# A change to a kernel

A Trainium2 kernel in Tile. Each change is traced through the code before it is run; then its result is given, and at the end why.

## The inputs

From the reference program:

~~~python
D_MODEL = 2048
BATCH = 1
SEQ = 256
DEPTH = 1
ATT_HEADS = 8
ATT_KV_HEADS = 2
HEAD_DIM = 128
IDX_HEADS = 8
IDX_DIM = 64
TOPK_MAX = 256
Q_BLOCK = 128
ROPE_THETA = 10000.0
ATT_SCALE = HEAD_DIM ** -0.5
IDX_SCALE = (IDX_HEADS * IDX_DIM) ** -0.5
HG_HEADS = 8
HG_KEY_DIM = 128
HG_VAL_DIM = 128
HG_CHUNK = 64
N_GROUPS = 4
EXPERTS_PER_GROUP = 8
N_EXPERTS = N_GROUPS * EXPERTS_PER_GROUP
EXPERT_FF = D_MODEL // 4
EPS = 1e-6
IN_SPLITS = (ATT_HEADS * HEAD_DIM, ATT_KV_HEADS * HEAD_DIM, ATT_KV_HEADS * HEAD_DIM,
             IDX_HEADS * IDX_DIM, IDX_DIM, IDX_HEADS,
             HG_HEADS * HG_KEY_DIM, HG_HEADS * HG_KEY_DIM, HG_HEADS * HG_VAL_DIM, HG_HEADS * HG_VAL_DIM,
             D_MODEL, D_MODEL)
IN_WIDTH = sum(IN_SPLITS)
kernel_name = 'hybrid_dsa_hgrn2_hmoe_block'
_first_inputs = setup_inputs
_narrow_inputs = setup_inputs
~~~

The reference program's inputs, by name, type and shape:

~~~text
x: float32 [1, 256, 2048]
c: float32 [1, 2048]
positions: int32 [1, 256]
w_ada: float32 [1, 2048, 12288]
b_ada: float32 [1, 12288]
g_norm1: float32 [1, 2048]
w_in: float32 [1, 2048, 10312]
g_head: float32 [1, 8, 128]
hg_lower_bounds: float32 [2, 1024]
w_attn_up: float32 [1, 1024, 2048]
w_hgrn_up: float32 [1, 1024, 2048]
w_out: float32 [1, 2048, 2048]
g_norm2: float32 [1, 2048]
w_router_group: float32 [1, 2048, 4]
b_router_group: float32 [1, 4]
w_router_expert: float32 [1, 2048, 32]
b_router_expert: float32 [1, 32]
w_exp_gate: float32 [1, 32, 2048, 512]
w_exp_up: float32 [1, 32, 2048, 512]
w_exp_down: float32 [1, 32, 512, 2048]
g_final: float32 [2048]
~~~

## The kernel

This version passes the check below. Parts that the changes do not touch are left out, as marked.

~~~python
from contextlib import ExitStack
import numpy as np
import concourse.bass as bass
from concourse import mybir
F32 = mybir.dt.float32
F32R = mybir.dt.float32r
I32 = mybir.dt.int32
AF = mybir.ActivationFunctionType
OP = mybir.AluOpType
AX = mybir.AxisListType
PSUM = bass.MemoryType.PSUM
D = 2048
S = 256
KT = D // 128
EPS = 1e-6
ATT_SCALE = 128 ** -0.5
IDX_SCALE = 512 ** -0.5
TOPK = 64
NEG = -1.0e30
LOWEST = -3.0e38
TAKEN = -3.3e38
C_HQ, C_HF, C_HI, C_HOG, C_GA, C_GH = 2120, 3144, 4168, 5192, 6216, 8264
N_EXP, CAP, FF = 32, 64, 512
R2 = 6
def _two_pi():
    parts, rest = [], 2 * np.pi
    for _ in range(2):
        m, e = np.frexp(rest)
        p = float(np.ldexp(np.floor(m * 4096), e - 12))
        parts.append(p)
        rest -= p
    return parts + [float(np.float32(rest))]
TWO_PI = _two_pi()
K_ID, K_IOTA, K_KEEP = 0, 128, 192
K_U, K_V, K_SU, K_NC, K_INV, K_CH, K_N = 192, 320, 448, 576, 704, 800, 802
def constants():
    k = np.zeros((128, K_N), np.float32)
    i = np.arange(128)
    same = (i[:, None] // 64) == (i[None, :] // 64)
    k[:, K_ID:K_ID + 128] = np.eye(128)
    k[:, K_U:K_U + 128] = same & (i[:, None] <= i[None, :])
    k[:, K_V:K_V + 128] = same & (i[:, None] > i[None, :])
    k[:, K_SU:K_SU + 128] = i[:, None] < i[None, :]
    k[:, K_NC:K_NC + 128] = i[None, :] > i[:, None]
    for c0, dim in ((K_INV, 128), (K_INV + 64, 64)):
        k[:, c0:c0 + dim // 2] = np.power(np.float32(10000.0), -np.arange(0, dim, 2, dtype=np.float32) / np.float32(dim))
    k[:, K_IOTA:K_IOTA + 64] = np.arange(64)
    k[:, K_CH] = i < 64
    k[:, K_CH + 1] = i >= 64
    return k
class Block:
    def __init__(self, nc, tc, a, tap=None):
        self.nc, self.tc, self.a = nc, tc, a
        self.tap = tap or (lambda name, ap: None)
        with ExitStack() as ctx:
            self.ctx = ctx
            self.cst = ctx.enter_context(tc.tile_pool(name="cst", bufs=1))
            self.big = ctx.enter_context(tc.tile_pool(name="big", bufs=1))
            self.psum = ctx.enter_context(tc.tile_pool(name="ps", bufs=1, space=PSUM))
            self.n = 0
            self.sec = "a"
            with tc.tile_pool(name="dense", bufs=1, reuse_waits="tile") as self.dn:
                self.prepare()
                self.router_weights()
                self.first_columns()
                self.side = [self.attention(), self.hgrn()]
                self.middle_columns()
                self.merge()
                self.project()
            with tc.tile_pool(name="moe", bufs=1, reuse_waits="tile") as self.moe:
                self.experts()
    def name(self, s):
        self.n += 1
        return f"{self.sec}_{s}{self.n}"
    def t8(self, shape, dt=F32):
        return self.big.tile(shape, dt, name=self.name("t8"), tag="t8", bufs=8)
    def t2(self, shape, dt=F32, tag="t2"):
        return self.dn.tile(shape, dt, name=self.name("t2"), tag=tag, bufs=25)
    def t1(self, shape, dt=F32):
        return self.dn.tile(shape, dt, name=self.name("t1"), tag="t1", bufs=6)
    def sm(self, shape, dt=F32):
        n = int(np.prod(shape[1:]))
        return self.dn.tile(shape, dt, name=self.name("sm"), tag="sm" if n <= 32 else "smm", bufs=40 if n <= 32 else 8)
    def keep(self, shape, dt=F32):
        return self.cst.tile(shape, dt, name=self.name("c"))
    def keepd(self, shape, dt=F32):
        return self.dn.tile(shape, dt, name=self.name("d"))
    def step(self, n=1):
        sec = self.sec
        for _ in range(n):
            while self.side:
                try:
                    next(self.side[0])
                    break
                except StopIteration:
                    self.side.pop(0)
        self.sec = sec
    def acc(self):
        return self.psum.tile([128, 512], F32, name=self.name("acc"), tag="acc", bufs=4)
    def misc(self):
        return self.psum.tile([128, 512], F32, name=self.name("ps"), tag="misc", bufs=3)
    def adabank(self):
        return self.psum.tile([128, 512], F32, name=self.name("ada"), tag="ada", bufs=1)
    def unit(self, src, shape):
        t = self.big.tile(shape, F32, name=self.name("u"), tag="ring", bufs=4)
        self.nc.sync.dma_start(t, src)
        return t
    def rsqrt(self, v, n):
        nc = self.nc
        sh = self.sm([128, 32], I32)
        nc.vector.tensor_scalar(sh[:, :n], v.bitcast(I32), 1, None, op0=OP.logical_shift_right)
        yi = self.sm([128, 32], I32)
        nc.vector.tensor_scalar(yi[:, :n], sh[:, :n], -1.0, float(0x5F3759DF), op0=OP.mult, op1=OP.add)
        y = yi.bitcast(F32)[:, :n]
        t = self.sm([128, 32])
        for _ in range(3):
            if n <= 2:
                for i in range(n):
                    nc.vector.scalar_tensor_tensor(t[:, i:i + 1], y[:, i:i + 1], v[:, i:i + 1], y[:, i:i + 1],
                                                   op0=OP.mult, op1=OP.mult)
            else:
                nc.vector.tensor_mul(t[:, :n], y, y)
                nc.vector.tensor_mul(t[:, :n], t[:, :n], v)
            nc.vector.tensor_scalar(t[:, :n], t[:, :n], -0.5, 1.5, op0=OP.mult, op1=OP.add)
            nc.vector.tensor_mul(y, y, t[:, :n])
        return y
    def mean_eps(self, ss, n):
        v = self.sm([128, 32])
        self.nc.vector.tensor_scalar(v[:, :ss.shape[-1]], ss, 1.0 / n, EPS, op0=OP.mult, op1=OP.add)
        return v[:, :ss.shape[-1]]
    def split_psum(self, ps, hi, lo, scale=1.0):
        nc = self.nc
        nc.scalar.activation(hi, ps, AF.Copy, scale=scale)
        if scale == 1.0:
            nc.vector.tensor_sub(lo, ps, hi.bitcast(F32))
        else:
            nc.vector.scalar_tensor_tensor(lo, ps, scale, hi.bitcast(F32), op0=OP.mult, op1=OP.subtract)
    def split_w(self, raw, n):
        nc = self.nc
        hi = self.dn.tile([128, 2, n], F32R, name=self.name("wr"), tag="wr", bufs=3)
        lo = self.dn.tile([128, 2, n], F32R, name=self.name("wl"), tag="wl", bufs=3)
        nc.scalar.activation(hi, raw, AF.Copy)
        nc.vector.tensor_sub(lo, raw, hi.bitcast(F32))
        return hi, lo
    def product(self, src, nk, c0, n, left, ps):
        nc = self.nc
        v = src.rearrange("(j p) c -> p j c", p=128)
        for u in range(nk // 4):
            raw = self.unit(v[:, 4 * u:4 * u + 4, c0:c0 + n], [128, 4, n])
            for q in range(2):
                hi, lo = self.split_w(raw[:, 2 * q:2 * q + 2, :], n)
                for jj in range(2):
                    j = 4 * u + 2 * q + jj
                    for t in range(2):
                        lr, ll = left(j, t)
                        self.three(ps[t][:, :n], lr, ll, hi[:, jj, :], lo[:, jj, :], j == 0, j == nk - 1)
            self.next_ada()
            self.step()
    def three(self, out, lr, ll, hi, lo, start, stop):
        mm = self.nc.tensor.matmul
        mm(out, lr, hi, start=start, stop=False)
        mm(out, lr, lo, start=False, stop=False)
        mm(out, ll, hi, start=False, stop=stop)
    def prepare(self):
# ... lines 165 to 169 left out
        crow = self.dn.tile([16, 128], F32, name="crow")
        nc.sync.dma_start(crow, a["c"].rearrange("o (r f) -> (o r) f", f=128))
        nc.sync.dma_start(k, a["consts"][:, 0:K_KEEP])
        rows = self.dn.tile([128, 128], F32, name="rows")
# ... lines 174 to 177 left out
        for t in range(2):
            x = self.t8([128, D])
            (nc.sync, nc.scalar)[t].dma_start(x, a["x"][0, t * 128:(t + 1) * 128, :])
            self.xt.append(x)
        q.dma_start(kd, a["consts"][:, K_KEEP:])
        grow = self.dn.tile([16, 128], F32, name="grow")
# ... lines 184 to 186 left out
        self.U, self.V, self.SU, self.NC = [kd[:, i - K_KEEP:i - K_KEEP + 128] for i in (K_U, K_V, K_SU, K_NC)]
# ... lines 188 to 195 left out
        ps = self.misc()
# ... lines 197 to 202 left out
        self.ca = ca
        self.mod = {n: self.keep([128, 16]) for n in ("sc2", "sh2", "gt1", "gt2")}
        self.ada_i = 0
        cpad = self.keepd([128, 16, 32])
# ... lines 207 to 210 left out
        ps = self.misc()
# ... lines 212 to 216 left out
        nc.vector.tensor_scalar(self.bsc[:, 16:], cols[:, 64:80], 1.0, None, op0=OP.add)
        self.yT = [self.t8([128, 8, 256]) for _ in range(2)]
        s1 = self.sm([128, 2])
        for t in range(2):
# ... lines 221 to 235 left out
        ps = self.misc()
# ... lines 237 to 254 left out
        ps = self.misc()
# ... lines 256 to 259 left out
    def ada_turn(self, ps):
        nc = self.nc
        part = self.t2([128, 512])
        nc.scalar.activation(part, ps, AF.Copy)
        tp = self.misc()
        for i in range(4):
            nc.tensor.transpose(tp[:, i * 128:(i + 1) * 128], part[:, i * 128:(i + 1) * 128], self.ident)
        return tp.rearrange("p (i c r) -> p i c r", i=4, c=4)
    def next_ada(self):
# ... lines 269 to 271 left out
        self.ada_i += 1
        name, base = (("sc2", 64), ("sh2", 48), ("gt1", 32), ("gt2", 80))[part]
        if j == 0:
            self.ada_ps = self.adabank()
# ... lines 276 to 279 left out
        if j == KT - 1:
            v = self.ada_turn(self.ada_ps)
            add = self.bsc[:, 16:32] if name == "sc2" else self.cols[:, base:base + 16]
            out = self.mod[name].rearrange("p (c i) -> p i c", c=4)
            self.nc.vector.tensor_add(out, v[:, :, :, 0], add.rearrange("p (c i) -> p i c", c=4))
    def first_columns(self):
# ... lines 286 to 288 left out
        va = a["w_ada"][0].rearrange("(j p) c -> p j c", p=128)
        self.hr = [self.t8([128, 8, 256], F32R) for _ in range(2)]
        self.hl = [self.t8([128, 8, 256], F32R) for _ in range(2)]
        self.zi = [self.dn.tile([128, 584], F32, name=self.name("zi"), tag="zi", bufs=2) for _ in range(2)]
        cols = [(0, 512), (512, 512), (1024, 512), (1536, 292), (1828, 292), (2120, 512), (2632, 512)]
# ... lines 294 to 310 left out
        for g in range(4):
            ps = bank[g]
            v = self.ada_turn(ps)[:, :, :, 0]
            G = self.sm([128, 4, 2])
# ... lines 315 to 321 left out
            for i in range(4):
# ... lines 323 to 325 left out
                nc.vector.tensor_scalar(h, self.yT[j // 8][:, j % 8, :], G[:, i, 0:1], G[:, i, 1:2], op0=OP.mult, op1=OP.add)
                nc.scalar.activation(hr, h, AF.Copy)
                nc.vector.tensor_sub(hl, h, hr.bitcast(F32))
            for c, (c0, n) in enumerate(cols):
# ... lines 330 to 338 left out
                for t in range(2):
                    if g == 0:
                        if n == 512:
                            z[t][c] = self.t2([128, 512])
                        else:
                            z[t][c] = self.zi[t][:, c0 - 1536:c0 - 1536 + n]
                        nc.scalar.activation(z[t][c], acc[t][:, :n], AF.Copy)
                    else:
                        nc.vector.tensor_add(z[t][c], z[t][c], acc[t][:, :n])
# ... lines 348 to 357 left out
    def left_h(self, j, t):
        s = slice(t * 128, (t + 1) * 128)
        return self.hr[j // 8][:, j % 8, s], self.hl[j // 8][:, j % 8, s]
# ... lines 361 to 400 left out
    def attention(self):
# ... lines 402 to 416 left out
        for t in range(2):
# ... lines 418 to 422 left out
            nc.tensor.transpose(ps[:, :128], ik2, self.ident)
            nc.scalar.activation(ikT[:, t * 128:(t + 1) * 128], ps[:, :128], AF.Copy)
        for t in range(2):
            self.rope(self.ziq[t], 8, 32, t, 64)
# ... lines 427 to 429 left out
            q = self.t2([128, 512])
            nc.scalar.activation(q, ps, AF.Copy)
            iqT.append(q)
            yield
# ... lines 434 to 467 left out
        for t in range(2):
            self.rope(self.zkv[t][:, 0:256], 2, 64, t, 0)
            ps = self.misc()
            for g in range(2):
                nc.tensor.transpose(ps[:, g * 128:(g + 1) * 128], self.zkv[t][:, g * 128:(g + 1) * 128], self.ident)
            nc.scalar.activation(kT[:, :, t * 128:(t + 1) * 128], ps[:, :256].rearrange("p (g s) -> p g s", g=2), AF.Copy)
            yield
            self.sec = "att"
        self.yaT = [self.t8([128, 8, 256], F32R) for _ in range(2)]
        for t in range(2):
            nk = 128 * (t + 1)
            for g in range(2):
# ... lines 480 to 484 left out
                qT = self.t2([128, 512])
                nc.scalar.activation(qT, ps, AF.Copy)
                P = []
                for i2 in range(2):
# ... lines 489 to 495 left out
                    L = self.t2([128, 2, 256])
# ... lines 497 to 511 left out
                for b in range(t + 1):
# ... lines 513 to 515 left out
                    pT = self.t2([128, 512])
                    nc.scalar.activation(pT, ps, AF.Copy)
                    nc.tensor.matmul(out, self.zkv[b][:, 256 + g * 128:256 + (g + 1) * 128], pT, start=b == 0, stop=b == t)
                s = slice(t * 128, (t + 1) * 128)
# ... lines 520 to 524 left out
    def dense_columns(self, c0):
        ps = [self.acc(), self.acc()]
        self.product(self.a["w_in"][0], KT, c0, 512, self.left_h, ps)
        return ps
    def gate2(self, dst, ps, tmp):
        self.nc.scalar.activation(tmp, ps, AF.Tanh, scale=0.5)
        self.nc.vector.scalar_tensor_tensor(dst, tmp, 1.0, ps, op0=OP.add, op1=OP.mult)
    def middle_columns(self):
# ... lines 533 to 537 left out
        for hh in range(2):
            AB = []
            for i in range(2):
                ps = self.misc()
                self.spread(self.lbc[:, 8 * i + 4 * hh:8 * i + 4 * hh + 4], ps)
                x = self.t2([128, 512])
                nc.scalar.activation(x, ps, AF.Copy)
                AB.append(x)
            A, B = AB
# ... lines 547 to 554 left out
            for t in range(2):
                v = self.t2([128, 512])
                nc.scalar.activation(v, ps[t], AF.Copy)
                self.v[t][hh] = v
        self.hog_columns()
# ... lines 560 to 576 left out
    def heads(self, x):
        return x.rearrange("p (h d) -> p h d", d=128)
    def hgrn(self):
# ... lines 580 to 584 left out
        for i in range(2):
            m = self.t2([128, 4, 128])
            nc.gpsimd.memset(m, 0.0)
            attm.append(m)
        self.yhT = [self.t8([128, 8, 256], F32R) for _ in range(2)]
        state = [None, None]
        late = []
        for hh in range(2):
            for t in range(2):
# ... lines 594 to 616 left out
                T = []
                for src in (qd, kd):
                    ps = self.misc()
                    for h in range(4):
                        nc.tensor.transpose(ps[:, h * 128:(h + 1) * 128], src[:, h * 128:(h + 1) * 128], self.ident)
                    d = self.t2([128, 4, 128])
                    nc.scalar.activation(d, self.heads(ps), AF.Copy)
                    T.append(d)
                qdT, kdT = T
                ps = self.misc()
                for h in range(4):
                    mm(ps[:, h * 128:(h + 1) * 128], kdT[:, h, :], qdT[:, h, :], start=True, stop=True)
                am = attm[hh]
                nc.vector.copy_predicated(am, keepm[:, None, :].to_broadcast([128, 4, 128]), self.heads(ps))
                yield
                self.sec = "hgrn"
                o = self.misc()
                for h in range(4):
                    mm(o[:, h * 128:(h + 1) * 128], am[:, h, :], v[:, h * 128:(h + 1) * 128], start=h == 0,
                       stop=False, skip_group_check=True)
                for c in range(2):
                    rows = slice(64 * c, 64 * c + 64)
                    st = state[hh]
                    if st is not None:
                        for h in range(4):
                            mm(o[rows, h * 128:(h + 1) * 128], qdT[:, h, rows], st[:, h, :], start=False, stop=True,
                               skip_group_check=True)
                    if t == 1 and c == 1:
                        break
                    up = self.misc()
                    for h in range(4):
                        mm(up[:, h * 128:(h + 1) * 128], ke[rows, h * 128:(h + 1) * 128], v[rows, h * 128:(h + 1) * 128],
                           start=True, stop=True)
                    new = self.t2([128, 4, 128])
                    if st is None:
                        nc.vector.tensor_copy(new, self.heads(up))
                    else:
                        for h in range(4):
                            nc.vector.scalar_tensor_tensor(new[:, h, :], st[:, h, :], dec[:, h, c:c + 1],
                                                           up[:, h * 128:(h + 1) * 128], op0=OP.mult, op1=OP.add)
                    state[hh] = new
                yield
                self.sec = "hgrn"
                on = self.t2([128, 4, 128])
                nc.scalar.activation(on, self.heads(o), AF.Copy)
                s2 = self.t2([128, 4, 128])
                nc.vector.tensor_mul(s2, on, on)
                ss = self.sm([128, 4])
                nc.vector.tensor_reduce(ss, s2, axis=AX.X, op=OP.add)
                r = self.rsqrt(self.mean_eps(ss, 128), 4)
                late.append((t, hh, on, r))
                yield
        for t, hh, on, r in late:
            while self.og[t][hh] is None:
                yield
            self.sec = "hgo"
            for h in range(4):
                nc.vector.scalar_tensor_tensor(on[:, h, :], on[:, h, :], r[:, h:h + 1],
                                               self.og[t][hh][:, h * 128:(h + 1) * 128], op0=OP.mult, op1=OP.mult)
            ps = self.misc()
            for h in range(4):
                nc.tensor.transpose(ps[:, h * 128:(h + 1) * 128], on[:, h, :], self.ident)
            s = slice(t * 128, (t + 1) * 128)
            self.split_psum(self.heads(ps), self.yhT[0][:, 4 * hh:4 * hh + 4, s], self.yhT[1][:, 4 * hh:4 * hh + 4, s])
            yield
        self.tap("yhT", self.yhT[0].bitcast(F32))
    def spread(self, col, ps):
        nc = self.nc
        dg = self.t2([128, 512])
        for i in range(4):
            nc.vector.tensor_scalar(dg[:, i * 128:(i + 1) * 128], self.ident, col[:, i:i + 1], None, op0=OP.mult)
        nc.tensor.matmul(ps, self.ones, dg, start=True, stop=True)
    def gates(self):
        self.sec = "gate"
        self.sig = [[None] * 8 for _ in range(2)]
        for c in range(8):
            ps = self.dense_columns(C_GA + 512 * c)
            for t in range(2):
                g = self.t2([128, 512])
                self.nc.scalar.activation(g, ps[t], AF.Tanh, scale=0.5)
                self.sig[t][c] = g
    def left_of(self, pair):
        def left(j, t):
            s = slice(t * 128, (t + 1) * 128)
            return pair[0][:, j, s], pair[1][:, j, s]
        return left
    def left_m(self, j, t):
        s = slice(t * 128, (t + 1) * 128)
        return self.mT[j // 8][0][:, j % 8, s], self.mT[j // 8][1][:, j % 8, s]
    def merge(self):
        self.sec = "up"
        nc, a = self.nc, self.a
        self.sec = "up"
        self.mT = [[self.t8([128, 8, 256], F32R) for _ in range(2)] for _ in range(2)]
        for c in range(4):
            for k, (w, left) in enumerate((("w_attn_up", self.yaT), ("w_hgrn_up", self.yhT))):
                ps = [self.acc(), self.acc()]
                self.product(a[w][0], 8, 512 * c, 512, self.left_of(left), ps)
                for t in range(2):
                    m = self.sig[t][4 * k + c]
                    nc.vector.scalar_tensor_tensor(m, m, 1.0, ps[t], op0=OP.add, op1=OP.mult)
            for t in range(2):
                m = self.sig[t][c]
                nc.vector.tensor_add(m, m, self.sig[t][4 + c])
                ps = self.misc()
                for i in range(4):
                    nc.tensor.transpose(ps[:, i * 128:(i + 1) * 128], m[:, i * 128:(i + 1) * 128], self.ident)
                s = slice(t * 128, (t + 1) * 128)
                g, j = c // 2, 4 * (c % 2)
                self.split_psum(self.heads(ps), self.mT[g][0][:, j:j + 4, s], self.mT[g][1][:, j:j + 4, s], scale=0.5)
    def router_weights(self):
        nc, a = self.nc, self.a
        q = nc.gpsimd
        wr = self.keepd([128, KT, 36])
        q.dma_start(wr[:, :, 0:4], a["w_router_group"][0].rearrange("(j p) e -> p j e", p=128))
        q.dma_start(wr[:, :, 4:36], a["w_router_expert"][0].rearrange("(j p) e -> p j e", p=128))
        br = self.keepd([128, 36])
        q.dma_start(br[:, 0:4], a["b_router_group"].to_broadcast([128, 4]))
        q.dma_start(br[:, 4:36], a["b_router_expert"].to_broadcast([128, 32]))
        self.wr, self.br = wr, br
        self.rev = self.keepd([128, 8])
        nc.vector.tensor_scalar(self.rev, self.k[:, K_IOTA:K_IOTA + 8], -1.0, 8.0, op0=OP.mult, op1=OP.add)
    def router_bias(self):
        nc = self.nc
        sh2, G2 = self.mod["sh2"], self.mod["sc2"]
        nc.vector.tensor_mul(G2, G2, self.cols[:, 112:128])
        tr = self.sm([128, 36])
        nc.vector.tensor_scalar(tr, self.wr[:, 0, :], sh2[:, 0:1], None, op0=OP.mult)
        for j in range(1, KT):
            nc.vector.scalar_tensor_tensor(tr, self.wr[:, j, :], sh2[:, j:j + 1], tr, op0=OP.mult, op1=OP.add)
        ps = self.misc()
        nc.tensor.matmul(ps[:, 0:36], self.ones, tr, start=True, stop=True)
        nc.vector.tensor_add(self.br, self.br, ps[:, 0:36])
        nc.vector.tensor_mul(self.wr, self.wr, G2[:, :, None].to_broadcast([128, KT, 36]))
    def project(self):
        self.sec = "out"
        nc, a = self.nc, self.a
        self.router_bias()
        self.x2 = [self.t8([128, D]) for _ in range(2)]
        ss = [self.sm([128, 4]) for _ in range(2)]
        rt = self.misc()
        for c in range(4):
            s = slice(512 * c, 512 * c + 512)
            gp = self.misc()
            self.spread(self.mod["gt1"][:, 4 * c:4 * c + 4], gp)
            gt = self.t2([128, 512])
            nc.scalar.activation(gt, gp, AF.Copy)
            ps = [self.acc(), self.acc()]
            self.product(a["w_out"][0], KT, 512 * c, 512, self.left_m, ps)
            x2 = []
            for t in range(2):
                x = self.t2([128, 512])
                nc.gpsimd.dma_start(x, a["x"][0, t * 128:(t + 1) * 128, s])
                x2.append(self.x2[t][:, s])
                nc.vector.tensor_mul(x2[t], ps[t], gt)
                nc.vector.tensor_add(x2[t], x2[t], x)
                scr = self.t2([128, 512])
                nc.scalar.activation(scr, x2[t], AF.Square, accum_out=ss[t][:, c:c + 1])
            for t in range(2):
                tp = self.misc()
                for i in range(4):
                    nc.tensor.transpose(tp[:, i * 128:(i + 1) * 128], x2[t][:, i * 128:(i + 1) * 128], self.ident)
                xT = self.t2([128, 512])
                if t:
                    nc.vector.tensor_copy(xT, tp)
                else:
                    nc.scalar.activation(xT, tp, AF.Copy)
                for i in range(4):
                    nc.tensor.matmul(rt[:, 64 * t:64 * t + 36], xT[:, i * 128:(i + 1) * 128], self.wr[:, 4 * c + i, :],
                                     start=c == 0 and i == 0 and t == 0, stop=c == 3 and i == 3, skip_group_check=True)
        rstd = self.keep([128, 2])
        v = self.sm([128, 2])
        for t in range(2):
            nc.vector.tensor_reduce(v[:, t:t + 1], ss[t], axis=AX.X, op=OP.add)
        r = self.rsqrt(self.mean_eps(v, D), 2)
        nc.vector.tensor_copy(rstd, r)
        self.rstd = rstd
        self.route(rt)
    def route(self, rt):
        self.sec = "route"
        nc = self.nc
        V = nc.vector
        T = lambda n, m: self.sm([128, n, m])
        g, e = T(2, 4), T(8, 8)
        for t in range(2):
            for out, c0, n in ((e[:, 4 * t:4 * t + 4, :].rearrange("p g e -> p (g e)"), 4, 32), (g[:, t, :], 0, 4)):
                V.scalar_tensor_tensor(out, rt[:, 64 * t + c0:64 * t + c0 + n], self.rstd[:, t:t + 1], self.br[:, c0:c0 + n],
                                       op0=OP.mult, op1=OP.add)
        self.tap("g", g)
        self.tap("e", e)
        def first(v, r, n):
            mx, eq, m = T(r, 1), T(r, n), T(r, 1)
            V.tensor_reduce(mx, v, axis=AX.X, op=OP.max)
            V.tensor_tensor(eq, v, mx.to_broadcast([128, r, n]), op=OP.is_equal)
            V.tensor_mul(eq, eq, self.rev[:, None, 0:n].to_broadcast([128, r, n]))
            V.tensor_reduce(m, eq, axis=AX.X, op=OP.max)
            V.tensor_tensor(eq, eq, m.to_broadcast([128, r, n]), op=OP.is_equal)
            return mx, eq
        m1, o1 = first(e, 8, 8)
        gmax, og = first(g, 2, 4)
        e2 = T(8, 8)
        V.scalar_tensor_tensor(e2, o1, LOWEST, e, op0=OP.mult, op1=OP.add)
        eg = T(2, 4)
        V.tensor_sub(eg, g, gmax.to_broadcast([128, 2, 4]))
        nc.scalar.activation(eg, eg, AF.Exp)
        m2, o2 = first(e2, 8, 8)
        pg = T(2, 1)
        V.tensor_reduce(pg, eg, axis=AX.X, op=OP.add)
        sel = self.keepd([128, 2, 32])
        self.comb = self.keep([128, 2, 32])
        sel8 = sel.rearrange("p t (g e) -> p (t g) e", e=8)
        comb8 = self.comb.rearrange("p t (g e) -> p (t g) e", e=8)
        og1 = og.rearrange("p t g -> p (t g)")[:, :, None].to_broadcast([128, 8, 8])
        V.tensor_add(sel8, o1, o2)
        V.tensor_mul(sel8, sel8, og1)
        ex = T(8, 1)
        V.tensor_sub(ex, m2, m1)
        nc.scalar.activation(ex, ex, AF.Exp)
        den = T(8, 1)
        V.tensor_scalar(den, ex, 1.0, None, op0=OP.add)
        d24 = den.rearrange("p (t g) o -> p t (g o)", t=2)
        V.tensor_mul(d24, d24, pg.to_broadcast([128, 2, 4]))
        V.reciprocal(den, den)
        V.tensor_mul(d24, d24, og)
        V.tensor_mul(comb8, o2, ex.to_broadcast([128, 8, 8]))
        V.tensor_add(comb8, comb8, o1)
        V.tensor_mul(comb8, comb8, den.to_broadcast([128, 8, 8]))
        pos = self.misc()
        su = self.SU
        nc.tensor.matmul(pos[:, 0:32], su, sel[:, 0, :], start=True, stop=True)
        nc.tensor.matmul(pos[:, 32:64], su, sel[:, 1, :], start=False, stop=False, skip_group_check=True)
        nc.tensor.matmul(pos[:, 32:64], self.ones, sel[:, 0, :], start=False, stop=True, skip_group_check=True)
        self.pos = self.keep([128, 2, 32])
        V.scalar_tensor_tensor(self.pos, pos[:, 0:64].rearrange("p (t e) -> p t e", t=2), 1.0, sel, op0=OP.add, op1=OP.mult)
        V.tensor_scalar(self.pos, self.pos, -1.0, None, op0=OP.add)
        self.over = self.keep([128, 2, 32])
        V.tensor_scalar(self.over, self.pos, float(CAP) - 0.5, None, op0=OP.is_gt)
        cnt = self.sm([128, 1])
        V.tensor_reduce(cnt, self.over.rearrange("p t e -> p (t e)"), axis=AX.X, op=OP.add)
        V.tensor_mul(self.over, self.over, self.comb)
        ps = self.misc()
        nc.tensor.matmul(ps[:, 0:1], self.ones, cnt, start=True, stop=True)
        self.flag = self.keep([128, 1], I32)
        V.tensor_copy(self.flag, ps[:, 0:1])
        self.tap("pos", self.pos)
        self.tap("comb", self.comb)
        for t in range(2):
            self.tap(f"x2{t}", self.x2[t])
    def room(self, shape):
        tag, pool = self.ring_order[self.ring_i % len(self.ring_order)]
        self.ring_i += 1
        bufs = {"ring": 4, "t8": 8, "ring2": R2}[tag]
        return pool.tile(shape, F32, name=self.name("u"), tag=tag, bufs=bufs)
    def slot(self, src, shape):
        t = self.room(shape)
        self.nc.sync.dma_start(t, src)
        return t
    def mt(self, shape, tag, bufs):
        return self.moe.tile(shape, F32, name=self.name(tag), tag=tag, bufs=bufs)
    def experts(self):
        self.sec = "moe"
        nc, a = self.nc, self.a
        V = nc.vector
        mm = nc.tensor.matmul
        self.ring_i = 0
        self.ring_order = [("ring", self.big)] * 4 + [("t8", self.big)] * 4 + [("ring2", self.moe)] * R2
        self.z = [self.t8([128, D]) for _ in range(2)]
        gt2 = self.moe.tile([128, D], F32, name="gt2")
        for c in range(4):
            ps = self.rows_of(self.mod["gt2"][:, 4 * c:4 * c + 4])
            V.tensor_copy(gt2[:, 512 * c:512 * c + 512], ps)
        iota = self.k[:, K_IOTA:K_IOTA + CAP]
        wg = a["w_exp_gate"][0].rearrange("e (j p) f -> e p j f", p=128)
        wu = a["w_exp_up"][0].rearrange("e (j p) f -> e p j f", p=128)
        wd = a["w_exp_down"][0].rearrange("e (j p) d -> e p j d", p=128)
        for g4 in range(N_EXP // 4):
            P = []
            for t in range(2):
                p = self.mt([128, 4, CAP], "P", 4)
                for i in range(4):
                    e = 4 * g4 + i
                    V.tensor_scalar(p[:, i, :], iota, self.pos[:, t, e:e + 1], self.rstd[:, t:t + 1], op0=OP.is_equal, op1=OP.mult)
                P.append(p.rearrange("p e s -> p (e s)"))
            xg = []
            if g4:
                self.gather(P, xg, KT)
            for pr in range(2):
                e0 = 4 * g4 + 2 * pr
                gT = []
                for i in range(2):
                    e = e0 + i
                    sl = slice((2 * pr + i) * CAP, (2 * pr + i + 1) * CAP)
                    gu = self.acc()
                    for u in range(4):
                        wgu = [self.slot(w[e, :, 4 * u:4 * u + 4, :], [128, 4, FF]) for w in (wg, wu)]
                        self.gather(P, xg, 4 * u + 4)
                        for jj in range(4):
                            j = 4 * u + jj
                            for k in range(2):
                                mm(gu[64 * k:64 * k + 64, :], xg[j][:, sl], wgu[k][:, jj, :], start=j == 0, stop=j == KT - 1,
                                   skip_group_check=True)
                    gs = self.mt([128, FF], "gu", 2)
                    V.tensor_copy(gs, gu)
                    ps = self.misc()
                    for f in range(4):
                        nc.tensor.transpose(ps[:, f * 128:(f + 1) * 128], gs[:, f * 128:(f + 1) * 128], self.ident)
                    v = ps.rearrange("p (f s) -> p f s", f=4)
                    si = self.mt([128, 4, CAP], "si", 2)
                    nc.scalar.activation(si, v[:, :, 0:CAP], AF.Silu)
                    h = self.mt([128, 4, CAP], "hT", 4)
                    V.tensor_mul(h, si, v[:, :, CAP:2 * CAP])
                    gT.append(h)
                ps = self.misc()
                for t in range(2):
                    p = self.mt([128, 2, CAP], "Pc", 4)
                    for i in range(2):
                        V.tensor_scalar(p[:, i, :], iota, self.pos[:, t, e0 + i:e0 + i + 1], self.comb[:, t, e0 + i:e0 + i + 1],
                                        op0=OP.is_equal, op1=OP.mult)
                    nc.tensor.transpose(ps[:, t * 128:(t + 1) * 128], p.rearrange("p e s -> p (e s)"), self.ident)
                sc = self.mt([128, 256], "S", 2)
                nc.scalar.activation(sc, ps[:, 0:256], AF.Copy)
                if e0 == N_EXP - 2:
                    self.prepare_finish()
                for c in range(4):
                    s = slice(512 * c, 512 * c + 512)
                    wdd = [self.slot(wd[e0 + i, :, :, s], [128, 4, 512]) for i in range(2)]
                    yp = self.acc()
                    for f in range(4):
                        for i in range(2):
                            mm(yp[64 * i:64 * i + 64, :], gT[i][:, f, :], wdd[i][:, f, :], start=f == 0, stop=f == 3,
                               skip_group_check=True)
                    ys = self.mt([128, 512], "ys", 4)
                    V.tensor_mul(ys, yp, gt2[:, s])
                    for t in range(2):
                        ps = self.misc()
                        mm(ps, sc[:, t * 128:(t + 1) * 128], ys, start=True, stop=True)
                        V.tensor_add(self.z[t][:, s], (self.x2 if e0 == 0 else self.z)[t][:, s], ps)
                    if e0 == N_EXP - 2:
                        self.scale_columns(c)
        self.overflow(wg, wu, wd, gt2)
        for t in range(2):
            self.tap(f"z{t}", self.z[t])
        self.finish()
    def overflow(self, wg, wu, wd, gt2):
        nc, tc = self.nc, self.tc
        V = nc.vector
        mm = nc.tensor.matmul
        n = nc.values_load(self.flag[0:1, 0:1], min_val=0, max_val=2 * S)
        with tc.If(n > 0):
            P = []
            for t in range(2):
                p = self.mt([128, 2, 128], "P", 4)
                V.memset(p, 0.0)
                V.tensor_scalar(p[:, t, :], self.ident, self.rstd[:, t:t + 1], None, op0=OP.mult)
                P.append(p.rearrange("p e s -> p (e s)"))
            self.ring_i, self.ring_order = 0, [("ring", self.big)] * 2
            room = [self.room([128, 8, 256]) for _ in range(2)]
            self.ring_i, self.ring_order = 0, [("ring2", self.moe)] * R2
            xg = self.gather(P, [], KT, [room[j // 8][:, j % 8, :] for j in range(KT)])
            with tc.For_i(0, N_EXP, 1) as e:
                pg = [self.acc(), self.acc()]
                pu = [self.acc(), self.acc()]
                one = bass.ds(e, 1)
                for u in range(4):
                    wgu = [self.slot(w[one, :, 4 * u:4 * u + 4, :].rearrange("o p j f -> p (o j) f"), [128, 4, FF]) for w in (wg, wu)]
                    for jj in range(4):
                        j = 4 * u + jj
                        for t in range(2):
                            for k, ps in ((0, pg), (1, pu)):
                                mm(ps[t], xg[j][:, t * 128:(t + 1) * 128], wgu[k][:, jj, :], start=j == 0, stop=j == KT - 1)
                hT = []
                for t in range(2):
                    h = self.mt([128, FF], "ys", 4)
                    nc.scalar.activation(h, pg[t], AF.Silu)
                    V.tensor_mul(h, h, pu[t])
                    ps = self.misc()
                    for f in range(4):
                        nc.tensor.transpose(ps[:, f * 128:(f + 1) * 128], h[:, f * 128:(f + 1) * 128], self.ident)
                    x = self.mt([128, FF], "gu", 2)
                    V.tensor_copy(x, ps)
                    hT.append(x)
                for c in range(4):
                    s = slice(512 * c, 512 * c + 512)
                    w = self.slot(wd[one, :, :, s].rearrange("o p j d -> p (o j) d"), [128, 4, 512])
                    for t in range(2):
                        ps = self.misc()
                        for f in range(4):
                            mm(ps, hT[t][:, f * 128:(f + 1) * 128], w[:, f, :], start=f == 0, stop=f == 3)
                        y = self.mt([128, 512], "ys", 4)
                        V.tensor_mul(y, ps, gt2[:, s])
                        z = self.z[t][:, s]
                        V.scalar_tensor_tensor(z, y, self.over[:, t, one], z, op0=OP.mult, op1=OP.add)
            for c in range(4):
                self.scale_columns(c)
    def gather(self, P, xg, upto, room=None):
        nc = self.nc
        while len(xg) < upto:
            j = len(xg)
            ps = self.misc()
            for t in range(2):
                nc.tensor.matmul(ps[:, 0:256], self.x2[t][:, j * 128:(j + 1) * 128], P[t], start=t == 0, stop=t == 1)
            x = room[j] if room else self.mt([128, 256], "xg", 22)
            nc.scalar.activation(x, ps[:, 0:256], AF.Identity, scale=self.mod["sc2"][:, j:j + 1], bias=self.mod["sh2"][:, j:j + 1])
            xg.append(x)
        return xg
    def rows_of(self, col):
        dg = self.mt([128, 512], "ys", 4)
        for i in range(4):
            self.nc.vector.tensor_scalar(dg[:, i * 128:(i + 1) * 128], self.ident, col[:, i:i + 1], None, op0=OP.mult)
        ps = self.acc()
        self.nc.tensor.matmul(ps, self.ones, dg, start=True, stop=True)
        return ps
    def prepare_finish(self):
        nc = self.nc
        self.zg = [self.t8([128, D]) for _ in range(2)]
        self.ss = [self.mt([128, 4], "ss", 2) for _ in range(2)]
        self.gf = []
        for c in range(4):
            ps = self.rows_of(self.gfin[:, 4 * c:4 * c + 4])
            for i in range(2):
                x = self.mt([128, 256], "xg", 22)
                nc.scalar.activation(x, ps[:, 256 * i:256 * i + 256], AF.Copy)
                self.gf.append(x)
    def scale_columns(self, c):
        nc = self.nc
        for t in range(2):
            z = self.z[t][:, 512 * c:512 * c + 512]
            scr = self.mt([128, 512], "ys", 4)
            nc.scalar.activation(scr, z, AF.Square, accum_out=self.ss[t][:, c:c + 1])
            for i in range(2):
                s = slice(512 * c + 256 * i, 512 * c + 256 * i + 256)
                nc.vector.tensor_mul(self.zg[t][:, s], self.z[t][:, s], self.gf[2 * c + i])
    def finish(self):
        self.sec = "fin"
        nc, a = self.nc, self.a
        V = nc.vector
        v = self.mt([128, 2], "s2", 2)
        for t in range(2):
            V.tensor_reduce(v[:, t:t + 1], self.ss[t], axis=AX.X, op=OP.add)
        self.sm = lambda shape, dt=F32: self.moe.tile(shape, dt, name=self.name("sm"), tag="sm", bufs=8)
        r = self.rsqrt(self.mean_eps(v, D), 2)
        for c in range(4):
            s = slice(512 * c, 512 * c + 512)
            nc.scalar.activation(self.zg[0][:, s], self.zg[0][:, s], AF.Copy, scale=r[:, 0:1])
            V.tensor_scalar(self.zg[1][:, s], self.zg[1][:, s], r[:, 1:2], None, op0=OP.mult)
            for t in range(2):
                nc.sync.dma_start(a["out"][0, t * 128:(t + 1) * 128, s], self.zg[t][:, s])
def body(nc, tc, a, tap=None):
    Block(nc, tc, a, tap)
_INS = ["x", "c", "positions", "w_ada", "b_ada", "g_norm1", "w_in", "g_head", "hg_lower_bounds", "w_attn_up", "w_hgrn_up",
        "w_out", "g_norm2", "w_router_group", "b_router_group", "w_router_expert", "b_router_expert",
        "w_exp_gate", "w_exp_up", "w_exp_down", "g_final"]
def kernel(**inputs):
    import concourse.bacc as bacc
    import concourse.tile as tile
    from concourse.bass_utils import run_bass_kernel_spmd
    nc = bacc.Bacc("TRN2", target_bir_lowering=False, num_devices=1)
    arrays = {n: np.ascontiguousarray(inputs[n]) for n in _INS}
    arrays["consts"] = constants()
    a = {n: nc.dram_tensor(n, v.shape, mybir.dt.from_np(v.dtype), kind="ExternalInput").ap() for n, v in arrays.items()}
    a["out"] = nc.dram_tensor("out", (1, S, D), F32, kind="ExternalOutput").ap()
    with tile.TileContext(nc) as tc:
        body(nc, tc, a)
    r = run_bass_kernel_spmd(nc, [arrays], core_ids=[0])
    return r.results[0]["out"]
~~~

## The check

Each version is built for the chip and then run in the instruction-level simulator with its race detector on. The run must end, and the outputs must be finite and agree with the reference within bounds. A version can fail by a data race, a semaphore race, a deadlock, NaN or inf, wrong values, a read of memory that it has not written, or a refusal by the build. The simulator fills memory that was never written with NaN and refuses most reads of bytes that still belong to an earlier tile. Tile gives a tile its slot at its first write; tiles of one tag take their slots in the order in which the code first writes them, while other ready work may be reordered; a deadlock over slots is found when the kernel is built.

## Change 1, to the kernel above

~~~diff
--- before.py
+++ after.py
@@ -21,7 +21,7 @@
 TAKEN = -3.3e38
 C_HQ, C_HF, C_HI, C_HOG, C_GA, C_GH = 2120, 3144, 4168, 5192, 6216, 8264
 N_EXP, CAP, FF = 32, 64, 512
-R2 = 6
+R2 = 7
 def _two_pi():
     parts, rest = [], 2 * np.pi
     for _ in range(2):
@@ -753,6 +753,7 @@
         nc, a = self.nc, self.a
         self.router_bias()
         self.x2 = [self.t8([128, D]) for _ in range(2)]
+        self.gt2 = self.t8([128, D])
         ss = [self.sm([128, 4]) for _ in range(2)]
         rt = self.misc()
         for c in range(4):
@@ -761,6 +762,9 @@
             self.spread(self.mod["gt1"][:, 4 * c:4 * c + 4], gp)
             gt = self.t2([128, 512])
             nc.scalar.activation(gt, gp, AF.Copy)
+            gp = self.misc()
+            self.spread(self.mod["gt2"][:, 4 * c:4 * c + 4], gp)
+            nc.scalar.activation(self.gt2[:, s], gp, AF.Copy)
             ps = [self.acc(), self.acc()]
             self.product(a["w_out"][0], KT, 512 * c, 512, self.left_m, ps)
             x2 = []
@@ -879,12 +883,9 @@
         V = nc.vector
         mm = nc.tensor.matmul
         self.ring_i = 0
-        self.ring_order = [("ring", self.big)] * 4 + [("t8", self.big)] * 4 + [("ring2", self.moe)] * R2
+        self.ring_order = [("ring", self.big)] * 4 + [("t8", self.big)] * 3 + [("ring2", self.moe)] * R2
         self.z = [self.t8([128, D]) for _ in range(2)]
-        gt2 = self.moe.tile([128, D], F32, name="gt2")
-        for c in range(4):
-            ps = self.rows_of(self.mod["gt2"][:, 4 * c:4 * c + 4])
-            V.tensor_copy(gt2[:, 512 * c:512 * c + 512], ps)
+        gt2 = self.gt2
         iota = self.k[:, K_IOTA:K_IOTA + CAP]
         wg = a["w_exp_gate"][0].rearrange("e (j p) f -> e p j f", p=128)
         wu = a["w_exp_up"][0].rearrange("e (j p) f -> e p j f", p=128)
@@ -1029,6 +1030,7 @@
     def prepare_finish(self):
         nc = self.nc
         self.zg = [self.t8([128, D]) for _ in range(2)]
+        self.ring_i, self.ring_order = 0, [("ring", self.big)] * 4 + [("ring2", self.moe)] * R2
         self.ss = [self.mt([128, 4], "ss", 2) for _ in range(2)]
         self.gf = []
         for c in range(4):
~~~

### Trace

1. The hunks, in order.
- `R2 = 7`: tag "ring2" in pool `moe` gets 7 slots of [128,4,512] fp32, 8 KiB per partition each.
- `self.gt2 = self.t8([128, D])`: a new tile of tag "t8" (8 slots, pool `big`), created in `project`.
- Per `c` in `project`: a second `gp = self.misc()` (PSUM tag "misc", 3 slots), a `spread` of `mod["gt2"]` (one "t2" tile `dg`, four VectorE ops, one matmul), and a ScalarE copy into `self.gt2[:, s]`.
- `experts`: the ring takes 3 "t8" entries instead of 4; the `moe` tile "gt2", four `rows_of` calls ("ys", "acc") and four copies go; `gt2 = self.gt2`.
- `prepare_finish`: the ring restarts on "ring" and "ring2" only.

2. Space. Pool `moe` loses "gt2" (2048 × 4 = 8192 bytes) and gains one "ring2" slot (4 × 512 × 4 = 8192 bytes). The net growth is zero. The tag "t8" keeps `bufs=8` and its 8 KiB size.

3. Operands. `spread` runs inside `project`, where pool `dense` is still open, so `t2` is valid. Its matmul writes 512 fp32 columns, one bank. ScalarE reads PSUM and writes an SBUF slice [128,512]; the Trainium skill, page "PSUM — Partial Sum Buffer", lists ScalarE as a reader of PSUM. All are legal.

4. Who writes `self.gt2` before its read? Trips c=0..3 write columns 0:512, 512:1024, 1024:1536, 1536:2048. The first read is `V.tensor_mul(ys, yp, gt2[:, s])` in `experts`, after all four. The values match the removed `rows_of`: both form `dg` from `ident` and the column, then `matmul(ps, self.ones, dg, ...)`.

5. The read of `mod["gt2"]` moves earlier. Is it written by the start of `project`? `next_ada` orders the parts sc2, sh2, gt1, gt2, with KT = 16 calls each if one `j` goes per call, 64 in all, and writes `self.mod[name]` at `j == KT - 1`. `product` calls it `nk // 4` times. `merge` gives 4 × 2 × 2 = 16 calls, `gates` 8 × 4 = 32, so 48, which completes gt1. The mapping of `ada_i` to `part` and `j`, and the `dense_columns` calls of `middle_columns` and `hog_columns`, are left out. The offsets C_HF, C_HI, C_HOG, C_GA lie 1024 apart, three groups of two 512-column blocks, which would add 24 calls, 72 ≥ 64. This stays open on unseen lines; an unwritten read here is possible, not shown.

6. "misc" in `project`. `rt = self.misc()` is first written at `nc.tensor.matmul(rt[:, 64 * t:64 * t + 36], ...)` at the end of c=0 and held to `route`. That leaves two slots from then on. The new `gp` is released after its ScalarE copy, provided that copy can run. That depends on `self.gt2` getting a slot.

7. "t8" slots at the entry to `project`. The four `self.mT` tiles are read by `left_m` in every `product` over `w_out`, so they live until c=3. `yaT` and `yhT` have their last reads in `merge`; `hr`, `hl` in the last `dense_columns`; `yT` in `first_columns`. The uses of `xt` are left out, but `project` reloads `x` by DMA. First writes come in this order: `gt2` (new, before `product` of c=0), then `x2[0]`, `x2[1]` at `nc.vector.tensor_mul(x2[t], ps[t], gt)`. The count is 4 + 1 + 2 = 7 of 8. Should slots go round in order, the next three after `mT` belonged to tiles older than `mT`, all finished by the end of `merge`. The copy gets its slot, so step 6 closes as well.

8. "t8" in `experts`. The ring has 4 + 3 + 7 = 14 entries, as before (4 + 4 + 6). `mT` is released after `project`. Long-lived tiles are `x2` ×2, `gt2`, and `z` ×2, first written at `V.tensor_add(self.z[t][:, s], ...)` at e0=0. That is 5, leaving 3 for weight tiles. Slot calls per pair: 2 × 8 + 8 = 24. On the first pair, calls 4, 5, 6 are "t8" (u=2 gate and up, u=3 gate), each released after its four-`jj` matmuls. Calls 18, 19, 20 are `wdd` of c=1 and the first of c=2. At most 2 tiles of one `wgu` or `wdd` list are needed together, and 2 ≤ 3. Can prefetched weights starve `z`? `z` is first written at c=0 (calls 16, 17), before call 18 in code order, and tiles of one tag are first written in that order. So call 18 comes after `z`. A middle pair behaves alike with 3 free slots.

9. The last pair, e0=30. `x2` has its last read in the main path at `self.gather(P, xg, KT)` of g4=7. But `overflow` calls `self.gather(P, [], KT, ...)`, and `gather` reads `self.x2[t][:, j * 128:(j + 1) * 128]`. So `x2` stays live through the `tc.If`. `z` is read there too, and `gt2` at `V.tensor_mul(y, ps, gt2[:, s])`. `self.zg` adds two, first written in `scale_columns(0)`. The live count is 2 + 2 + 1 + 2 = 7 of 8.

10. Weight tiles after `prepare_finish`. Before the change, the last `wdd` calls were numbers 376..383; 376 mod 14 = 12, giving indices 12, 13, 0..5, two of them "t8" for c=3, with 6 live plus 2 = 8, which agrees with `bufs=8`. With `gt2` that would need 9. The new line resets the ring before the `for c` loop: 8 calls take indices 0..3 ("ring") and 4..7 ("ring2"), none "t8". The length is 11, and `self.ring_i % len(self.ring_order)` stays in range. Earlier "t8" weight tiles of this pair (calls 360..375, indices 10..13, 0..11, so three "t8") are read by the `gu` matmuls, which need nothing from `zg`. They release, and `zg` finds two of the three slots.

11. `overflow`. It sets its own `ring_order`: two "ring" tiles for `room`, then "ring2" × 7. No "t8" tile is created inside the `If` or the `For_i`. The loop needs two `wgu` tiles at once out of 7 slots. `bufs` comes from `R2` in `room` for every "ring2" tile, so it is consistent. `gt2` is now a tile of pool `big` read inside the `If`, written wholly outside it; `big` stays open on the `ExitStack`.

12. Removed block and neighbours. The removed lines carry no manual waits; their "ys" and "acc" tiles had no other reader. The new ScalarE copy sits between the `gt` copy and the `split_w` copies. It waits on a matmul that needs only `dg` and a "misc" slot, and on the end of `merge` reads. None of these waits on later ScalarE work. One more short-lived "t2" tile per trip fits in 25 slots.

13. Weighing. Slot counts peak at 7 of 8 in `project` for the tiles of step 7, and at the last pair, and at 8 in the middle with only short-lived weights filling the rest. The riskiest slot access is `zg` beside `gt2`, closed by the ring reset in `prepare_finish`. The riskiest read is `self.mod["gt2"]` in `project`, resting on the call count of step 5, which likely reaches 72. No printed line shows a fault, so the version is expected to pass.

Verdict before the run: it passes the check (chance of passing: 77 in 100).

### Result

The version passed the check.

## Why change 1 passed

A near version deadlocked:

~~~text
DeadlockException: Deadlock detected!
Tile moe_u2466_10749 (needed by I-10750, InstDMACopy from kernel.py::876) is waiting for a slot of tag 't8' of pool 'big' (bufs=8); all of that tag's slots are held by moe_t81307_6534, moe_t81308_6535, moe_t82421_10612, moe_t82422_10613, moe_u2465_10747, out_t81131_5676, out_t81132_5677, out_t81133_5678.
If the tiles on a line above must be live at the same time, raise bufs= for their tag or give some of them another tag.
  line 1079, in kernel: with tile.TileContext(nc) as tc:
~~~

From that version to this one:

~~~diff
--- before.py
+++ after.py
@@ -1031,4 +1031,5 @@
         nc = self.nc
         self.zg = [self.t8([128, D]) for _ in range(2)]
+        self.ring_i, self.ring_order = 0, [("ring", self.big)] * 4 + [("ring2", self.moe)] * R2
         self.ss = [self.mt([128, 4], "ss", 2) for _ in range(2)]
         self.gf = []
~~~

The deciding place is tag "t8" (`bufs=8`) at the last expert pair. The rule comes from the code and the message: tiles of one tag that are live together must fit in `bufs`.

With `self.gt2 = self.t8([128, D])`, seven tiles are long-lived there: `x2` ×2, `gt2`, `z` ×2 and `zg` ×2. `overflow` still reads the first five, and `finish` reads `zg`.

Each pair makes 24 `slot` calls, so the last `wdd` calls are 376..383. In the 14-entry ring these are indices 12, 13, 0..5, so c=3 would take 4 and 5, both "t8". Both tiles are needed together, because `for f in range(4): for i in range(2): mm(...)` reads `wdd[1]` before the last read of `wdd[0]`. That makes 9 slots.

The near version's message fits this count. By the section prefix and counter in `name`, the holders are `x2` and `gt2` (out_t81131, out_t81132, out_t81133), `z` (moe_t81307, moe_t81308), `zg` (moe_t82421, moe_t82422) and `wdd[0]` (moe_u2465), while `wdd[1]` (moe_u2466) waits. That deadlock arose at build, so no program reached a chip.

The line `self.ring_i, self.ring_order = 0, [("ring", self.big)] * 4 + [("ring2", self.moe)] * R2` sends all eight calls to "ring" and "ring2". The original kernel was safe with 6 + 2 = 8, since its `gt2` lay in `moe`. On a chip: not run.

The trace in hindsight. The forecast was right. Steps 9 and 10 decided it: 7 long-lived "t8" tiles, 9 needed without the ring reset, which the near version's deadlock confirms.

Step 13 is false in "peak at 7 of 8 ... at the last pair": before `zg` is written, five long-lived tiles plus the weight tiles of calls 368, 369 and 370 can hold 8.

Step 5 rested on left-out lines of `next_ada`, `middle_columns` and `hog_columns` for its 72 calls. The pass settles for the simulator that `mod["gt2"]` is written before `project` reads it. Step 7 rested on the unseen uses of `xt` and a guess at slot order; the build shows `gt2` gets its slot.

To carry over. When a long-lived tile moves into a tag that also serves a rotating weight ring, count the tag's live tiles at the last trip, including those a later `tc.If` block still reads, and run the ring index by hand to see how many tiles needed together land on that tag.
